# A change to a kernel

A Trainium2 kernel in raw Bass. Each change is traced through the code before it is run; then its result is given, and at the end why.

## The inputs

From the reference program:

~~~python
D_MODEL = 1024
BATCH = 1
SEQ = 256
DEPTH = 1
N_MEM = 256
EPS = 1e-5
NEG = -1e30
BIG = 1e30
N_HEADS_A = 8
N_KV_A = 2
HG_A = N_HEADS_A // N_KV_A
DH_A = 64
CMP_BLOCK = 32
CMP_STRIDE = 16
SUB_PER_CMP = CMP_BLOCK // CMP_STRIDE
SLC_BLOCK = 64
SUB_PER_SLC = SLC_BLOCK // CMP_STRIDE
N_SEL = 16
WINDOW = 512
PHI_HIDDEN = 128
Q_BLOCK = 64
N_HEADS_B = 4
DH_B = 128
CONV_K = 4
CHUNK = 64
NSA_Q = N_HEADS_A * DH_A
NSA_KV = N_KV_A * DH_A
NSA_GATES = 3 * N_HEADS_A
M_INNER = N_HEADS_B * DH_B
IN_COLS = NSA_Q + 6 * NSA_KV + NSA_GATES + 2 * M_INNER + 2 * N_HEADS_B + 2 * D_MODEL
N_HEADS_X = 4
DH_X = D_MODEL // N_HEADS_X
N_EXPERTS = 32
TOP_K = 4
D_FF = D_MODEL
SWIGLU_LIMIT = 7.0
SWIGLU_ALPHA = 1.702
MOE_BLOCK = 256
kernel_name = 'hybrid_nsa_mlstm_moe_block'
~~~

## The kernel

This version passes the check below. Parts that the changes do not touch are left out, as marked.

~~~python
from contextlib import ExitStack
import concourse.bass as bass
from concourse import mybir
F32 = mybir.dt.float32
I32 = mybir.dt.int32
ALU = mybir.AluOpType
ACT = mybir.ActivationFunctionType
AX = mybir.AxisListType
P = 128
T = 256
TT = T // P
D = 1024
C = D // P
EPS = 1e-5
NEG = -1e30
HA, DA = 8, 64
# ... lines 17 to 20 left out
HM, DM = 4, 128
HX = 4
NE, TOPK = 32, 4
SLOTS = 64
MORE = T // SLOTS - 1
NBLK = NE + T * TOPK // SLOTS - 1
# ... lines 27 to 33 left out
GB0 = GA0 + D
# ... lines 35 to 37 left out
SLOT_N = 6
SLOT_W = 4096
PIECES = ["q", "kcvs", "kwg", "xm", "phik", "phiv", "op", "ga0", "ga1", "gb0", "gb1",
# ... lines 41 to 46 left out
EXPERT_PIECES = ["gu0", "gu1", "gu2", "gu3", "dn0", "dn1"]
HEADS = 3
# ... lines 49 to 81 left out
BANKS = 8
ROUTING = [("rt", 4), ("slot", 5), ("pos", 7), ("cnt", 6), ("rank", 7), ("meta", 6), ("blk", 7)]
def placed_groups():
    at, uses = {}, [0] * BANKS
    for name, b in [(name, i % BANKS) for i, name in enumerate(group_order())] + ROUTING:
        at[name] = (b, uses[b])
        uses[b] += 1
    return at
AT = placed_groups()
YB = 0
GBK, UBK, XBK, ZBK = 4, 5, 6, 7
def program(nc, A, out):
    ctx = ExitStack()
    with ctx:
        def sb(name, shape, dt=F32):
            return ctx.enter_context(nc.sbuf_tensor(name, shape, dt))
        def sem(name):
            return ctx.enter_context(nc.semaphore(name))
        ps = ctx.enter_context(nc.psum_tensor("ps", [P, BANKS, 512], F32))
        ring = sb("ring", [P, SLOT_N, SLOT_W])
        r_x = sb("r_x", [P, TT * D])
        r_odd = [sb(f"r_odd{j}", [P, SLOT_W]) for j in range(HEADS)]
        r_at, r_mem = r_odd[0][:, 0:TT * D], r_odd[0][:, TT * D:SLOT_W]
        r_tp, r_hT = r_odd[1][:, 0:2 * HM * T], r_odd[1][:, 2 * HM * T:SLOT_W]
# ... lines 106 to 131 left out
        def small(n):
            small_at[0] += n
            assert small_at[0] <= 512
            return sm[:, small_at[0] - n:small_at[0]]
        ss, msq, std, rstd = small(8), small(8), small(8), small(8)
        rmaskc = small(2 * CW).rearrange("p (t j) -> p t j", t=TT)
        mmaskc = small(2 * CW).rearrange("p (t j) -> p t j", t=TT)
        gates = small(TT * 3 * HA).rearrange("p (t h b) -> p t h b", t=TT, b=3)
        kcT = small(2 * CW).rearrange("p (g j) -> p g j", g=2)
        bif = small(2)
        cmcol = small(16).rearrange("p (k t h) -> p k t h", k=2, t=TT)
        emcol = small(8).rearrange("p (t h) -> p t h", t=TT)
        nmax = small(4)
        rsum = small(4)
        rinv = small(4)
        fac = small(4)
        cst = small(16)
        den = small(4)
        hsum = small(8)
        hst = small(8)
        brow = small(NE)
        cst2 = small(16)
        lnm = small(8)
# ... lines 155 to 160 stand in the diff
        mem_tok = r_mem.rearrange("p (t d) -> p t d", t=TT)
        vx = mem_tok
        xs = r_xs.rearrange("p (t d) -> p t d", t=TT)
        mqk = r_xs.rearrange("p (h k t) -> p h k t", h=HM, k=2)
        hT = r_hT.rearrange("p (c t) -> p c t", c=C)
        memT = r_memT[:].rearrange("p (c t) -> p c t", c=C)
        oxT = memT
# ... lines 168 to 193 left out
        junk = {"mix": r_hT, "mem": r_memT, "x": r_xs, "ffn": r_xs}
# ... lines 195 to 220 left out
        iota_s = r_q[:, 256:256 + 2 * SLOTS]
        cur = r_q[:, 400:400 + SLOTS]
        bgu_rows = r_ga[:, 0:512]
        bdn_rows = r_so[0:NE, :]
        gfin = r_xmc[:, 0:D]
        odd_slot = [r.rearrange("p (k n) -> p k n", k=2) for r in r_odd]
        x_rows = r_x[:].rearrange("p (t j q k) -> p t j k q", t=TT, j=4, k=2)
        gain_ffn = gain2.unsqueeze(2).broadcast_to([P, C, SLOTS])
        gain_half = [gain2[:, 4 * q:4 * q + 4].unsqueeze(2).broadcast_to([P, 4, 2 * SLOTS]) for q in range(2)]
        xg = r_memT[:].rearrange("p (b c s) -> p b c s", b=2, c=C)
# ... lines 231 to 233 left out
        y_slot = r_kx[:, 1024:1536]
# ... lines 235 to 237 left out
        loaded = [sem(f"loaded{i}") for i in range(SLOT_N)]
        freed = [sem(f"freed{i}") for i in range(SLOT_N)]
        filled = [sem(f"filled{i}") for i in range(BANKS)]
        drained = [sem(f"drained{i}") for i in range(BANKS)]
        vrow_clear, vec_loaded, gmix_loaded = sem("vrow_clear"), sem("vec_loaded"), sem("gmix_loaded")
        x_loaded, mem_loaded = sem("x_loaded"), sem("mem_loaded")
        small_loaded, wm_loaded, x_again, wr_loaded = sem("small_loaded"), sem("wm_loaded"), sem("x_again"), sem("wr_loaded")
        late_loaded, gfin_loaded = sem("late_loaded"), sem("gfin_loaded")
        odd_loaded = [sem(f"odd_loaded{j}") for j in range(HEADS)]
        odd_freed = [sem(f"odd_freed{j}") for j in range(HEADS)]
        consts, p_chain = sem("consts"), sem("p_chain")
        v_chain, a_chain = sem("v_chain"), sem("a_chain")
        sq_done, msq_ready = sem("sq_done"), sem("msq_ready")
        std_ready, xs_ready = sem("std_ready"), sem("xs_ready")
        gate_e, blk_ready, gelu_in = sem("gate_e"), sem("blk_ready"), sem("gelu_in")
        gelu_e, gelu_done = sem("gelu_e"), sem("gelu_done")
        fabs_ready, softp_ready = sem("fabs_ready"), sem("softp_ready")
        rows_ready, em_done = sem("rows_ready"), sem("em_done")
        conv_ready, silu_e, xc_ready = sem("conv_ready"), sem("silu_e"), sem("xc_ready")
        cm_in, cm_e, cm_done = sem("cm_in"), sem("cm_e"), sem("cm_done")
        s_max, s_exp = sem("s_max"), sem("s_exp")
        s_fac, s_prob = sem("s_fac"), sem("s_prob")
        dm_e, var_ready, lstd_ready = sem("dm_e"), sem("var_ready"), sem("lstd_ready")
        hn_ready, merged_ready = sem("hn_ready"), sem("merged_ready")
        cx_max, cx_inv, cx_prob = sem("cx_max"), sem("cx_inv"), sem("cx_prob")
        r_top, r_exp, r_gate = sem("r_top"), sem("r_exp"), sem("r_gate")
        r_ovf, r_sel = sem("r_ovf"), sem("r_sel")
        place_ready, placeg_ready = sem("place_ready"), sem("placeg_ready")
        gathered, xg_ready = sem("gathered"), sem("xg_ready")
# ... lines 267 to 274 stand in the diff
        for n, name in enumerate(PIECES):
            s = n % SLOT_N
            dmas[s] += DMAS.get(name, 1)
            slot_of[name], need[name] = s, 16 * dmas[s]
        eslot = {name: (len(PIECES) + j) % SLOT_N for j, name in enumerate(EXPERT_PIECES)}
        def bank(name):
            return ps[:, AT[name][0], :]
# ... lines 282 to 287 left out
        def is_block(i, n):
            return isinstance(i, int) and i == n
        def wslot(name, rows_, width):
            return ring[:, slot_of[name], 0:rows_ * width].rearrange("p (c n) -> p c n", c=rows_)
# ... lines 292 to 294 left out
        gu_dram = A["w_gu"].rearrange("l e (j p k) n -> (l e) j p k n", k=2, p=P)
        dn_dram = A["w_down"].rearrange("l e (j p k) n -> (l e) j p k n", k=4, p=P)
        more = slice(NE, NE + 16)
        block = ctx.enter_context(nc.Block())
        @block.sync
        def _(sp):
            sp.dma_start(gmix, A["g_mix"][0].rearrange("(c p) -> c p", p=P)).then_inc(gmix_loaded, 16)
            x_dram = A["x"][0].rearrange("(t p) d -> p t d", p=P)
            for t in range(TT):
                sp.dma_start(x_tok[:, t], x_dram[:, t]).then_inc(x_loaded, 16)
            def piece(name):
                s = slot_of[name]
                n = PIECES.index(name)
                if n >= SLOT_N:
                    filled_of(sp, LAST_USE[PIECES[n - SLOT_N]])
# ... lines 310 to 319 left out
                elif name in ("phik", "phiv"):
                    w = wslot(name, CMP_BLOCK, P)
                    src = A["w_phi1_" + name[-1]][0].rearrange("(s d) n -> d s n", d=DA)
                    pairs = [(w[g * DA:(g + 1) * DA], src) for g in range(2)]
# ... lines 324 to 328 left out
                elif name == "ua":
                    pairs = [(wslot(name, PAIRS, D), A["w_up_a"][0].rearrange("(c p) n -> p c n", p=P))]
                elif name == "ub":
                    pairs = [(wslot(name, HM, D), A["w_up_b"][0].rearrange("(c p) n -> p c n", p=P))]
                else:
                    src = {"kx": "w_k_x", "vx": "w_v_x", "om": "w_o_mix", "qx": "w_q_x", "ox": "w_o_x"}[name[:2]]
                    a = 512 * int(name[2])
                    pairs = [(w8, cols(A[src], a, a + 512))]
                for dst, src in pairs:
                    sp.dma_start(dst, src).then_inc(loaded[s], 16)
            piece("q")
            m_dram = A["mem"][0].rearrange("(t p) d -> p t d", p=P)
            for t in range(TT):
                sp.dma_start(mem_tok[:, t], m_dram[:, t]).then_inc(mem_loaded, 16)
            sp.wait_ge(vrow_clear, 1)
            for name, r, n in (("g_x", R_X, C), ("g_mem", R_MEM, C), ("g_ffn", R_FFN, C),
                               ("b_conv", R_BC, HM), ("mh_gain", R_GAIN, HM), ("skip_m", R_SKIP, HM)):
                sp.dma_start(vrow[r:r + n, :], A[name][0].rearrange("(c p) -> c p", p=P)).then_inc(vec_loaded, 16)
            sp.dma_start(vrow[R_WC:R_WC + 4 * HM, :], A["w_conv"][0].rearrange("r (c p) -> (r c) p", p=P))\
                .then_inc(vec_loaded, 16)
            for r, name in ((R_PEK, "pe_cmp_k"), (R_PEV, "pe_cmp_v")):
                for g in range(2):
                    sp.dma_start(vrow[r:r + CMP_BLOCK, g * DA:(g + 1) * DA], A[name][0]).then_inc(vec_loaded, 16)
            for name in ("kcvs", "kwg", "xm"):
                piece(name)
            sp.wait_ge(consts, 1)
            sp.dma_start(bif[0:HM, 0:1], A["b_i"][0].rearrange("(h a) -> h a", a=1)).then_inc(small_loaded, 16)
            sp.dma_start(bif[0:HM, 1:2], A["b_f"][0].rearrange("(h a) -> h a", a=1)).then_inc(small_loaded, 16)
            sp.dma_start(w2[:, 0], A["w_phi2_k"][0]).then_inc(small_loaded, 16)
            sp.dma_start(w2[:, 1], A["w_phi2_v"][0]).then_inc(small_loaded, 16)
            sp.dma_start(brow, A["b_router"].partition_broadcast(P)[:, 0]).then_inc(small_loaded, 16)
            for k, name in enumerate(("w_q_m", "w_k_m", "w_v_m")):
                sp.dma_start(wm[:, k], A[name][0].rearrange("h d e -> d h e")).then_inc(wm_loaded, 16)
            for name in PIECES[4:]:
                piece(name)
            def expert_piece(e, j):
                name = EXPERT_PIECES[j]
                s = eslot[name]
                if j < 4:
                    dst, src = ring[:, s].rearrange("p (k n) -> p k n", k=2), gu_dram[e, j]
                else:
                    dst, src = ring[:, s].rearrange("p (k n) -> p k n", k=4), dn_dram[e, j - 4]
                sp.dma_start(dst, src).then_inc(loaded[s], 16)
            def first_block(part):
                for j in part:
                    filled_of(sp, LAST_USE[PIECES[len(PIECES) + j - SLOT_N]])
                    expert_piece(0, j)
            def odd_half(e, j, k):
                sp.dma_start(odd_slot[j][:, k], gu_dram[e, j][:, k]).then_inc(odd_loaded[j], 16)
            def odd_heads(p):
                for j in range(HEADS):
                    sp.wait_ge(odd_freed[j], p)
                    sp.dma_start(odd_slot[j], gu_dram[p * 2 + 1, j]).then_inc(odd_loaded[j], 16)
            def even_heads(p):
                for j in range(HEADS):
                    sp.wait_ge(freed[eslot[EXPERT_PIECES[j]]], p)
                    expert_piece(p * 2, j)
            def others(i):
                for j in range(HEADS, 6):
                    sp.wait_ge(freed[eslot[EXPERT_PIECES[j]]], i)
                    expert_piece(i, j)
            first_block(range(2))
            filled_of(sp, "pv3")
            odd_half(1, 0, 0)
            filled_of(sp, "ub3")
            odd_half(1, 2, 0)
            first_block(range(2, 4))
            filled_of(sp, "ox3")
# ... lines 397 to 399 left out
            sp.wait_ge(sq_done, 8)
            odd_half(1, 2, 1)
            filled_of(sp, "rt")
            odd_half(1, 1, 1)
            even_heads(1)
            others(1)
            for p in (1, 2):
                odd_heads(p)
                others(p * 2)
                even_heads(p + 1)
                others(p * 2 + 1)
            with sp.Fori(3, NE // 2 - 1) as p:
                others(p * 2)
# ... lines 413 to 421 stand in the diff
                with sp.Fori(NE, nblk) as i:
                    e = sp.value_load(cnt_i[0:1, bass.ds(i - (NE - 1), 1)], min_val=0, max_val=NE - 1)
                    for j in range(6):
# ... lines 425 to 433 stand in the diff
            def link(ins):
                count[0] += 1
                ins.then_inc(p_chain, 1)
                pool.wait_ge(p_chain, count[0])
            pool.memset(vrow[:], 0.0).then_inc(vrow_clear, 1)
            pool.memset(hid_rows, 0.0)
            link(pool.memset(ident[:], 0.0))
# ... lines 441 to 460 left out
            pool.dma_start(x_tok, A["x"][0].rearrange("(t p) d -> p t d", p=P)).then_inc(x_again, 16)
# ... lines 462 to 473 left out
            pool.iota(iota_s, pattern=[[0, 2], [1, SLOTS]], base=0, channel_multiplier=0, allow_small_or_imprecise_dtypes=True)
# ... lines 475 to 482 left out
            pool.dma_start(gfin, A["g_final"].rearrange("(a d) -> a d", a=1).partition_broadcast(P))\
                .then_inc(gfin_loaded, 16)
        @block.scalar
        def _(act):
            count = [0]
            def link(ins):
                count[0] += 1
                ins.then_inc(a_chain, 1)
                act.wait_ge(a_chain, count[0])
            def squares(n, name, src, prefix=None):
                for t in range(TT):
# ... lines 494 to 496 left out
                    nc.scalar.activation(junk[name][:, t * D:(t + 1) * D], src[:, t], ACT.Square,
                                         accum_out=ss[:, 2 * n + t:2 * n + t + 1]).then_inc(sq_done, 1)
                act.wait_ge(msq_ready, n + 1)
                nc.scalar.activation(std[:, 2 * n:2 * n + 2], msq[:, 2 * n:2 * n + 2], ACT.Sqrt).then_inc(std_ready, 1)
            def gained(name, dst, g0, n):
                filled_of(act, name)
                b, _ = AT[name]
                for j in range(2):
                    last = nc.scalar.activation(dst[:, 2 * n + j], bank(name)[:, j * T:(j + 1) * T], ACT.Copy,
                                                scale=vT[:, g0 + 2 * n + j:g0 + 2 * n + j + 1])
                last.then_inc(drained[b], 1)
            def copy(name, dst, src, func=ACT.Copy, **kw):
                filled_of(act, name)
                nc.scalar.activation(dst, src, func, **kw).then_inc(drained[AT[name][0]], 1)
            def square_root_table():
                nc.scalar.activation(warm, warm, ACT.Sqrt)
            act.wait_ge(consts, 1)
            square_root_table()
            act.wait_ge(x_loaded, 32)
            squares(0, "mix", x_tok)
# ... lines 517 to 525 left out
            for half in range(2):
                for g in range(2):
                    nc.scalar.activation(kskw[half * DA:(half + 1) * DA, 1, g], bank("kwvw")[g * DA:(g + 1) * DA, 0:T],
                                         ACT.Copy)
            nc.scalar.activation(vsvw[:, 1], bank("kwvw")[:, T:2 * T].rearrange("p (t e) -> p t e", t=TT), ACT.Copy)\
                .then_inc(drained[AT["kwvw"][0]], 1)
            drained_of(act, "gn")
            nc.scalar.activation(gates[:].rearrange("p t h b -> p (t h b)"),
                                 gates[:].rearrange("p t h b -> p (t h b)"), ACT.Tanh, scale=0.5).then_inc(gate_e, 1)
            copy("xm0", xm[:, 0:2], bank("xm0").rearrange("p (c t) -> p c t", c=2))
            act.wait_ge(fabs_ready, 1)
            link(nc.scalar.activation(rows[:, 3], rows[:, 2], ACT.Exp, scale=-1.0))
            nc.scalar.activation(rows[:, 3], rows[:, 3], ACT.Ln, bias=1.0).then_inc(softp_ready, 1)
            act.wait_ge(conv_ready, 1)
            nc.scalar.activation(r_xc, r_tmp, ACT.Tanh, scale=0.5).then_inc(silu_e, 1)
# ... lines 541 to 543 left out
            copy("op0", so[:, 0], bank("op0"), ACT.Tanh, scale=0.5)
            act.wait_ge(gelu_in, 1)
            nc.scalar.activation(hid2, hid2, ACT.Tanh, scale=0.7978845608028654).then_inc(gelu_e, 1)
            copy("op1", so[:, 1], bank("op1"), ACT.Tanh, scale=0.5)
# ... lines 548 to 550 left out
            nc.scalar.activation(emcol, cmcol[:, 1], ACT.Exp, scale=-1.0).then_inc(em_done, 1)
            def filler(name):
                kind, n = name[:2], int(name[2])
                if kind == "ga":
                    copy(name, sga[:, 2 * n:2 * n + 2], bank(name).rearrange("p (c t) -> p c t", c=2),
                         ACT.Tanh, scale=0.5)
                elif kind == "gb":
                    copy(name, sgb[:, 2 * n:2 * n + 2], bank(name).rearrange("p (c t) -> p c t", c=2),
                         ACT.Tanh, scale=0.5)
                elif kind == "kx":
                    copy(name, kx[:, 2 * n:2 * n + 2], bank(name).rearrange("p (c t) -> p c t", c=2))
            for h in range(HA + 1):
                if h >= 1:
                    copy(f"ta{h - 1}", pT[:, (h - 1) % 2, 0], bank(f"ta{h - 1}"))
                if h < HA:
                    for t in range(TT):
                        act.wait_ge(s_max, 2 * h + t + 1)
                        for b in range(2):
                            last = nc.scalar.activation(pr[:, t, b, 0:P * (t + 1)], pr[:, t, b, 0:P * (t + 1)],
                                                        ACT.Exp, bias=nmax[:, 2 * t + b:2 * t + b + 1],
                                                        accum_out=rsum[:, 2 * t + b:2 * t + b + 1])
# ... lines 572 to 574 left out
                    for t in range(TT):
                        act.wait_ge(s_fac, 2 * h + t + 1)
                        for b in range(2):
                            last = nc.scalar.activation(pr[:, t, b, 0:P * (t + 1)], pr[:, t, b, 0:P * (t + 1)],
                                                        ACT.Copy, scale=fac[:, 2 * t + b:2 * t + b + 1])
                        last.then_inc(s_prob, 1)
                if h == 1:
                    for m in range(HM):
                        filled_of(act, f"mq{m}")
                        nc.scalar.activation(mqk[:, m, 0], bank(f"mq{m}")[:, 0:T], ACT.Copy)
                        nc.scalar.activation(mqk[:, m, 1], bank(f"mq{m}")[:, T:2 * T], ACT.Copy,
                                             scale=float(DM) ** -0.5).then_inc(drained[AT[f"mq{m}"][0]], 1)
                if 2 <= h <= 5:
                    m = h - 2
                    drained_of(act, f"mb{m}")
                    nc.scalar.activation(r_dm[:, (m % 2) * 512:(m % 2) * 512 + 384],
                                         r_dm[:, (m % 2) * 512:(m % 2) * 512 + 384], ACT.Exp,
                                         scale=-1.0).then_inc(dm_e, 1)
                if h == 7:
                    act.wait_ge(var_ready, 1)
                    nc.scalar.activation(hst, lnm, ACT.Sqrt).then_inc(lstd_ready, 1)
# ... lines 596 to 601 left out
            square_root_table()
            squares(2, "x", x_tok, "om")
            copy("qx0", qx[:, 0:2], bank("qx0").rearrange("p (c t) -> p c t", c=2))
            copy("qx1", qx[:, 2:4], bank("qx1").rearrange("p (c t) -> p c t", c=2))
            def cross_exp(h):
                act.wait_ge(cx_max, h + 1)
                for t in range(TT):
                    j = 2 * (h % 2) + t
                    last = nc.scalar.activation(px[h // 2][:, j], bank(f"sx{h}")[:, t * T:(t + 1) * T], ACT.Exp,
                                                bias=nmaxx[:, 2 * h + t:2 * h + t + 1], scale=rs16[:, t:t + 1],
                                                accum_out=rsumx[:, 2 * h + t:2 * h + t + 1])
                last.then_inc(drained[AT[f"sx{h}"][0]], 1)
            def cross_scale(h):
                act.wait_ge(cx_inv, h + 1)
                for t in range(TT):
                    j = 2 * (h % 2) + t
                    last = nc.scalar.activation(px[h // 2][:, j], px[h // 2][:, j], ACT.Copy,
                                                scale=rinvx[:, 2 * h + t:2 * h + t + 1])
# ... lines 620 to 630 left out
            cross_exp(3)
            cross_scale(3)
            for h in range(HX):
                cross_out(h)
            square_root_table()
            squares(3, "ffn", x_tok, "ro")
            act.wait_ge(r_top, 1)
# ... lines 638 to 666 stand in the diff
            def begin(name):
                b, turn = AT[name]
                if turn:
                    pe.wait_ge(drained[b], turn)
                return ps[:, b, :]
            def end(name, ins):
                ins.then_inc(filled[AT[name][0]], 1)
            def weights(name):
                pe.wait_ge(loaded[slot_of[name]], need[name])
            def transpose4(name, src, n):
                o = begin(name)
                for j in range(2):
                    for t in range(TT):
                        last = nc.tensor.transpose(o[:, j * T + t * P:j * T + t * P + P],
                                                   src[:, t, (2 * n + j) * P:(2 * n + j + 1) * P], ident[:])
                end(name, last)
            def feature_group(name, ws, src, kk=C, ready=None):
                o = begin(name)
                for j, w in enumerate(ws):
                    for k in range(kk):
                        if ready and j == 0:
                            ready(k)
                        last = mm(o[:, j * T:(j + 1) * T], w(k), src[:, k, :], start=(k == 0), stop=(k == kk - 1))
                return last
            def token_part(o, w, n, src, t, ready=None):
                for k in range(C):
                    if ready:
                        ready(k)
                    last = mm(o, src[:, k, t * P:(t + 1) * P], w[:, k, 0:n], start=(k == 0), stop=(k == C - 1))
# ... lines 696 to 793 left out
            def filler(name):
# ... lines 795 to 798 left out
                if kind in ("ga", "gb"):
                    src = hT
                else:
                    src = memT
# ... lines 803 to 806 left out
                else:
                    j = 2 * (n % 2)
                    last = feature_group(name, [stationary(w, j), stationary(w, j + 1)], src)
                end(name, last)
            for h in range(HA + 1):
# ... lines 812 to 886 left out
                if h >= 2 and h % 2 == 0:
# ... lines 888 to 893 left out
                    vg = slice(g * DA, (g + 1) * DA)
# ... lines 895 to 912 left out
            for n in range(4):
                w = wslot("ua", PAIRS, D)
# ... lines 915 to 918 left out
                w = wslot("ub", HM, D)
                end(f"ub{n}", feature_group(f"ub{n}", [stationary(w, 2 * n), stationary(w, 2 * n + 1)], ybT, HM))
            def token_group(prefix, piece_name, src, n, t, ready):
                weights(f"{piece_name}{n}")
                name = f"{prefix}{n}_{t}"
                end(name, token_part(begin(name), wslot(f"{piece_name}{n}", C, 512), 512, src, t, ready))
            def project_and_turn(prefix, piece_name, src, turned, ready):
                token_group(prefix, piece_name, src, 0, 0, ready)
                token_group(prefix, piece_name, src, 0, 1, ready)
                token_group(prefix, piece_name, src, 1, 0, ready)
                drained_of(pe, f"{prefix}0_0")
                drained_of(pe, f"{prefix}0_1")
                transpose4(f"{turned}0", x_tok, 0)
                transpose4(f"{turned}1", x_tok, 1)
                token_group(prefix, piece_name, src, 1, 1, ready)
                drained_of(pe, f"{prefix}1_0")
                drained_of(pe, f"{prefix}1_1")
                transpose4(f"{turned}2", x_tok, 2)
                transpose4(f"{turned}3", x_tok, 3)
# ... lines 938 to 990 left out
            for t in range(TT):
                for n in range(2):
                    b = YB + 2 * t + n
                    drained_of(pe, [name for name in AT if AT[name][0] == b][-1])
                    mm(ps[:, b, :], ident[:], x_tok[:, t, n * 512:(n + 1) * 512], start=True, stop=False,
# ... lines 996 to 1002 left out
            def gather_half(buf, q):
                for c in range(4):
                    for t in range(TT):
                        last = mm(ps[:, buf, c * P:(c + 1) * P], x_rows[:, t, 2 * q + c // 2, c % 2],
                                  place[:, t], start=(t == 0), stop=(t == 1))
                last.then_inc(gathered, 1)
            def gather_late():
                for c in range(C):
                    for t in range(TT):
                        last = mm(ps[:, XBK, c * SLOTS:(c + 1) * SLOTS], x_rows[:, t, c // 2, c % 2],
                                  place[:, t, 0:SLOTS], start=(t == 0), stop=(t == 1))
                last.then_inc(gathered, 1)
            def scatter():
                for t in range(TT):
                    for n in range(2):
# ... lines 1018 to 1024 stand in the diff
                              skip_group_check=True)
                return last
            def slots_by_expert():
                o = begin("pos")
                mm(o[0:NE, 0:T], mask[:, 0], strict, start=True, stop=False)
                mm(o[0:NE, P:T], mask[:, 1], strict[:, 0:P], start=False, stop=True)
                for t in range(TT):
# ... lines 1032 to 1053 left out
                    mm(o[:, t * 16:(t + 1) * 16], ones[0:NE, 0:P], blkoff[:, more], start=False, stop=True)
                    last = mm(o[:, (2 + t) * 16:(3 + t) * 16], gateT[:, t * P:(t + 1) * P], blksel[:, more],
                              start=True, stop=True)
                end("blk", last)
            def down_biases():
                drained_of(pe, "cnt")
                for t in range(TT):
# ... lines 1061 to 1066 stand in the diff
                    return lambda k, a: odd_slot[j][:, k, a:a + 512]
                s = eslot[EXPERT_PIECES[j]]
                pe.wait_ge(loaded[s], uses * 16 + (16 * dmas[s] + 16))
                w = ring[:, s].rearrange("p (k n) -> p k n", k=2 if j < 4 else 4)
                return lambda k, a: w[:, k, a:a + 512]
            def biases():
                for b in range(2):
                    for n in range(2):
                        q = 2 * b + n
                        mm(ps[n * SLOTS:(n + 1) * SLOTS, GBK + b, :], cur[q * NE:(q + 1) * NE, :],
                           bgu_rows[q * NE:(q + 1) * NE, :], start=True, stop=False, skip_group_check=True)
            def gate_up(xs_, i, heads_used, odd, after):
# ... lines 1079 to 1084 stand in the diff
                    last.then_inc(odd_freed[j] if odd and j < HEADS else freed[eslot[EXPERT_PIECES[j]]], 1)
                    after(j)
            def turn_places():
                for t in range(TT):
                    last = nc.tensor.transpose(ps[:, GBK, t * P:(t + 1) * P], placeg[:, t], ident[:])
                last.then_inc(pt_done, 1)
            def turn_hidden():
                for c in range(4):
                    last = nc.tensor.transpose(ps[:, ZBK, c * P:(c + 1) * P], hact_rows[:, c], ident[:])
                last.then_inc(ht_done, 1)
            def down(i, odd):
# ... lines 1096 to 1101 stand in the diff
            def tables(j):
                if j == 0:
                    slots_by_expert()
                    gates_and_counts()
                elif j == 1:
                    further_ranks()
                elif j == 2:
# ... lines 1109 to 1113 left out
            def expert_block(i, pair, buf, odd, with_tables=False):
                pe.wait_ge(xg_ready, pair * 2 + 2)
                if with_tables:
                    pe.wait_ge(yslot_ready, i)
                gate_up(lambda kk: xg[:, buf, kk, odd * SLOTS:(odd + 1) * SLOTS], i, pair, odd,
                        tables if with_tables else lambda j: None)
                if not is_block(i, 0):
                    pe.wait_ge(yslot_ready, i)
# ... lines 1122 to 1126 left out
                if not (is_block(i, NE - 2) or is_block(i, NE - 1)):
                    pe.wait_ge(place_ready, pair + 2)
                    pe.wait_ge(xg_ready, i + 2)
                    gather_half(XBK, odd)
                pe.wait_ge(h_ready, i + 1)
                turn_hidden()
                if not is_block(i, NE - 1):
                    pe.wait_ge(cur_ready, i + 2)
                    pe.wait_ge(scat_ready, i + 1)
                    biases()
                pe.wait_ge(hT_ready, i + 1)
                down(i, odd)
            def late_block(i):
                pe.wait_ge(place_ready, i - (NE // 2 - 1))
                gather_late()
                pe.wait_ge(cur_ready, i + 1)
                biases()
                pe.wait_ge(xg_ready, i + 1)
                gate_up(lambda kk: xg[:, 0, kk, 0:SLOTS], i, i - NE // 2, False, lambda j: None)
                pe.wait_ge(placeg_ready, i + 1)
                pe.wait_ge(g_limited, i + 1)
                turn_places()
                pe.wait_ge(h_ready, i + 1)
                turn_hidden()
                pe.wait_ge(hT_ready, i + 1)
                down(i, False)
                pe.wait_ge(yslot_ready, i + 1)
                pe.wait_ge(scat_ready, i + 1)
                scatter()
            def four_blocks(n, tables_in=None):
                for e in range(4):
                    expert_block(n * 4 + e, n * 2 + e // 2, e // 2, e % 2, e == tables_in)
            for name in group_order()[-BANKS:]:
                if AT[name][0] in (XBK, ZBK):
                    drained_of(pe, name)
            drained_of(pe, "rt")
# ... lines 1163 to 1165 left out
            gather_half(ZBK, 1)
            pe.wait_ge(late_loaded, 16 * 6)
            pe.wait_ge(cur_ready, 1)
            biases()
            four_blocks(0)
            with pe.Fori(1, 6) as n:
                four_blocks(n)
            four_blocks(6, 0)
            four_blocks(7)
            pe.wait_ge(yslot_ready, NE)
            pe.wait_ge(scat_ready, NE)
            scatter()
            nblk = pe.value_load(cnt_i[0:1, 0:1], min_val=NE, max_val=NBLK)
            with pe.If(nblk > NE):
                with pe.Fori(NE, nblk) as i:
                    late_block(i)
        @block.vector
        def _(dve):
            count = [0]
            V = nc.vector
            def link(ins):
                count[0] += 1
                ins.then_inc(v_chain, 1)
                dve.wait_ge(v_chain, count[0])
            def drain(name, ins):
                ins.then_inc(drained[AT[name][0]], 1)
            def norm(n, src, dst):
                dve.wait_ge(sq_done, 2 * n + 2)
                V.tensor_scalar(msq[:, 2 * n:2 * n + 2], ss[:, 2 * n:2 * n + 2], 1.0 / D, EPS, ALU.mult, ALU.add)\
                    .then_inc(msq_ready, 1)
                dve.wait_ge(std_ready, n + 1)
                link(V.reciprocal(rstd[:, 2 * n:2 * n + 2], std[:, 2 * n:2 * n + 2]))
                for t in range(TT if dst is not None else 0):
                    V.tensor_scalar(dst[:, t], src[:, t], rstd[:, 2 * n + t:2 * n + t + 1], None, ALU.mult)\
                        .then_inc(xs_ready, 1)
            def gained(name, dst, g0, n):
                filled_of(dve, name)
                g = vT[:, g0 + 2 * n:g0 + 2 * n + 2].unsqueeze(2).broadcast_to([P, 2, T])
                drain(name, V.tensor_tensor(dst[:, 2 * n:2 * n + 2],
# ... lines 1205 to 1210 left out
            norm(0, x_tok, xs)
# ... lines 1212 to 1310 left out
            link(V.reciprocal(cst, cst))
# ... lines 1312 to 1329 left out
            for h in range(HA + 1):
# ... lines 1331 to 1335 left out
                if h < HA:
# ... lines 1337 to 1348 left out
                    for t in range(TT):
                        dve.wait_ge(s_exp, 2 * h + t + 1)
                        link(V.reciprocal(rinv[:, 2 * t:2 * t + 2], rsum[:, 2 * t:2 * t + 2]))
# ... lines 1352 to 1357 left out
                if 3 <= h <= 6:
# ... lines 1359 to 1366 left out
                    link(V.reciprocal(den[:, 2:4], den[:, 0:2]))
                    for t in range(TT):
                        last = V.scalar_tensor_tensor(out=hs[:, t, m], in0=num[:, t, 0:DM],
                                                      scalar=den[:, 2 + t:3 + t], in1=so[:, t, m * DM:(m + 1) * DM],
                                                      op0=ALU.mult, op1=ALU.mult,
                                                      accum_out=hsum[:, t * HM + m:t * HM + m + 1])
# ... lines 1373 to 1390 left out
                if h == 6:
# ... lines 1392 to 1399 left out
                    V.tensor_scalar(lnm, lnm, 1.0 / DM, EPS, ALU.mult, ALU.add).then_inc(var_ready, 1)
# ... lines 1401 to 1429 left out
            def residual(prefix, n, t, scale):
# ... lines 1431 to 1433 left out
                drain(name, V.scalar_tensor_tensor(out=xv, in0=bank(name), scalar=scale, in1=xv, op0=ALU.mult,
                                                   op1=ALU.add))
            def residual_and_turned(prefix, scale, turned, g0):
                for n, t in ((0, 0), (0, 1), (1, 0)):
                    residual(prefix, n, t, scale)
                gained(f"{turned}0", hT, g0, 0)
                gained(f"{turned}1", hT, g0, 1)
                residual(prefix, 1, 1, scale)
# ... lines 1442 to 1446 left out
            link(V.tensor_scalar(rs16, rstd[:, 4:6], float(2 * P) ** -0.5, None, ALU.mult))
            def cross_max(h):
                name = f"sx{h}"
                j = slice(2 * h, 2 * h + 2)
# ... lines 1451 to 1454 left out
            def cross_inv(h):
                drained_of(dve, f"sx{h}")
                V.reciprocal(rinvx[:, 2 * h:2 * h + 2], rsumx[:, 2 * h:2 * h + 2]).then_inc(cx_inv, 1)
# ... lines 1458 to 1477 left out
            for t in range(TT):
                last = V.scalar_tensor_tensor(out=lg[:, t], in0=bank("rt")[:, t * NE:(t + 1) * NE],
                                              scalar=rstd[:, 6 + t:7 + t], in1=brow, op0=ALU.mult, op1=ALU.add)
# ... lines 1481 to 1503 left out
            link(V.reciprocal(gsum[:, 2:4], gsum[:, 0:2]))
# ... lines 1505 to 1514 left out
            def pick_expert(i):
                V.tensor_copy(cur, blksel4[:, bass.ds(i, 1)].broadcast_to([P, SLOTS])).then_inc(cur_ready, 1)
            def find_slots(i, experts):
                for e in range(experts):
                    for t in range(TT):
                        last = V.tensor_scalar(place[:, t, e * SLOTS:(e + 1) * SLOTS], iota_s[:, 0:SLOTS],
                                               pos_b[:, t, bass.ds(i + e, 1)], rstd[:, 6 + t:7 + t],
                                               ALU.is_equal, ALU.mult)
                last.then_inc(place_ready, 1)
            def take_half(n, bank_, buf, q):
                dve.wait_ge(gathered, n + 1)
                V.tensor_tensor(xg[:, buf, 4 * q:4 * q + 4], ps[:, bank_, :].rearrange("p (c s) -> p c s", c=4),
                                gain_half[q], ALU.mult).then_inc(xg_ready, 1)
            def take_late(i):
                dve.wait_ge(gathered, i + 1)
                V.tensor_tensor(xg[:, 0, :, 0:SLOTS], ps[:, XBK, :].rearrange("p (c s) -> p c s", c=C), gain_ffn,
                                ALU.mult).then_inc(xg_ready, 1)
            def further_blocks():
# ... lines 1533 to 1541 left out
                for c in range(MORE):
                    last = V.tensor_scalar(ovf[:, c:c + 1], cnt, float(SLOTS * (c + 1)), None, ALU.is_gt)
# ... lines 1544 to 1557 left out
                link(V.tensor_scalar(blkoff[:, more], sel3[:, 0], -float(SLOTS), None, ALU.mult))
                link(V.scalar_tensor_tensor(out=blkoff[:, more], in0=sel3[:, 1], scalar=-float(2 * SLOTS),
                                            in1=blkoff[:, more], op0=ALU.mult, op1=ALU.add))
                V.scalar_tensor_tensor(out=blkoff[:, more], in0=sel3[:, 2], scalar=-float(3 * SLOTS),
# ... lines 1562 to 1575 left out
            def hidden(i):
                dve.wait_ge(freed[eslot["gu3"]], i + 1)
                V.tensor_scalar(gact, ps[:, GBK, :], 7.0, None, ALU.min).then_inc(g_limited, 1)
                V.tensor_scalar(uact, ps[:, UBK, :], -7.0, 7.0, ALU.max, ALU.min).then_inc(g_chain, 1)
# ... lines 1580 to 1586 left out
            def hidden_turned(i):
                dve.wait_ge(ht_done, i + 1)
                V.tensor_copy(hactT.rearrange("p c n s -> p (c n s)"), ps[:, ZBK, :]).then_inc(hT_ready, 1)
            def block_steps(i, buf, odd, with_tables=False):
                if not is_block(i, 0):
                    dve.wait_ge(scat_ready, i)
                places_with_gates(i)
                if not odd and not is_block(i, NE - 2):
                    find_slots(i + 2, 2)
                if with_tables:
                    further_blocks()
                hidden(i)
                if not is_block(i, NE - 1):
                    pick_expert(i + 1)
                if not (is_block(i, NE - 2) or is_block(i, NE - 1)):
                    take_half(i + 2, XBK, 1 - buf, odd)
                hidden_turned(i)
# ... lines 1604 to 1611 left out
            def four_blocks(n, tables_in=None):
                for e in range(4):
                    block_steps(n * 4 + e, e // 2, e % 2, e == tables_in)
            find_slots(0, 2)
            pick_expert(0)
            dve.wait_ge(late_loaded, 16 * 6)
            take_half(0, XBK, 0, 0)
            take_half(1, ZBK, 0, 1)
            four_blocks(0)
            with dve.Fori(1, 6) as n:
# ... lines 1622 to 1642 stand in the diff
        "w_gu", "b_gu", "w_down", "b_down", "g_final"]
def kernel(**inputs):
    import numpy as _np
    import concourse.bacc as _bacc
    from concourse import mybir as _mybir
    from concourse.bass_utils import run_bass_kernel_spmd as _run
    nc = _bacc.Bacc("TRN2", target_bir_lowering=False, num_devices=1)
# ... lines 1650 to 1654 left out
    out = nc.dram_tensor("out_0_dram", (1, T, D), F32, kind="ExternalOutput").ap()
# ... lines 1656 to 1658 left out
~~~

## The check

Each version is built for the chip and then run in the instruction-level simulator with its race detector on. The run must end, and the outputs must be finite and agree with the reference within bounds. A version can fail by a data race, a semaphore race, a deadlock, NaN or inf, wrong values, a read of memory that it has not written, or a refusal by the build. The simulator fills memory that was never written with NaN and refuses most reads of bytes that still belong to an earlier tile. The race detector takes semaphore waits and drains, with what follows from them, as order. Queue order serves between TensorE's matmuls and transposes, except in the row-tile case below; on another engine it does not order a compute instruction's write after an earlier compute instruction's read, whatever the distance. It also counts as data races, when nothing orders them, two engines on one PSUM bank and 32-partition quadrant, reads included; two matmuls from different row tiles of one tiling mode into one bank and quadrant; and two Pool instructions in which different Q7 cores both read or both write the same 16 partitions, the cores being counted from each operand's start partition. A wait on an engine's compute instruction covers its earlier compute instructions. Most reads of SBUF or PSUM bytes last written under another tensor's name are refused, padding included.

## Change 1, to the kernel above

~~~diff
--- before.py
+++ after.py
@@ -155,6 +155,7 @@
         warm = small(1)
         nmaxx, rsumx, rinvx, rs16 = small(8), small(8), small(8), small(2)
         iota_p = small(2)
+        eps_col = small(1)
         gain2 = small(C)
         x_tok = r_x[:].rearrange("p (t d) -> p t d", t=TT)
         pT = r_x[:].rearrange("p (b k n) -> p b k n", b=2, k=2)
@@ -267,8 +268,9 @@
         g_limited, sig_done, h_ready = sem("g_limited"), sem("sig_done"), sem("h_ready")
         cur_ready, ht_done, hT_ready, g_chain = sem("cur_ready"), sem("ht_done"), sem("hT_ready"), sem("g_chain")
         pt_done, scat_ready = sem("pt_done"), sem("scat_ready")
-        yslot_ready, scattered = sem("yslot_ready"), sem("scattered")
-        fin_sq, fin_v, fin_std = sem("fin_sq"), sem("fin_v"), sem("fin_std")
+        yslot_ready, scattered = sem("yslot_ready"), [sem(f"scattered{t}") for t in range(TT)]
+        rest_loaded = [sem(f"rest_loaded{j}") for j in range(6 - HEADS)]
+        eps_ready, fin_std, fin_rstd = sem("eps_ready"), sem("fin_std"), sem("fin_rstd")
         out_ready, out_sem = sem("out_ready"), sem("out_sem")
         slot_of, need = {}, {}
         dmas = [0] * SLOT_N
@@ -413,9 +415,18 @@
                 odd_heads(p)
                 others(p * 2 + 1)
                 even_heads(p + 1)
+            def last_others():
+                for j in range(HEADS, 6):
+                    s = eslot[EXPERT_PIECES[j]]
+                    sp.wait_ge(freed[s], NE - 1)
+                    n = 2 if j < 4 else 4
+                    dst = ring[:, s].rearrange("p (k n) -> p k n", k=n)
+                    src = gu_dram[NE - 1, j] if j < 4 else dn_dram[NE - 1, j - 4]
+                    sp.dma_start(dst[:, 0:n // 2], src[:, 0:n // 2]).then_inc(loaded[s], 16)
+                    sp.dma_start(dst[:, n // 2:n], src[:, n // 2:n]).then_inc(rest_loaded[j - HEADS], 16)
             others(NE - 2)
             odd_heads(NE // 2 - 1)
-            others(NE - 1)
+            last_others()
             drained_of(sp, "meta")
             nblk = sp.value_load(cnt_i[0:1, 0:1], min_val=NE, max_val=NBLK)
             with sp.If(nblk > NE):
@@ -425,9 +436,11 @@
                         sp.wait_ge(freed[eslot[EXPERT_PIECES[j]]], i - NE // 2 if j < HEADS else i)
                         expert_piece(e, j)
             for t in range(TT):
-                sp.wait_ge(out_ready, t + 1)
-                sp.dma_start(out[0, t * P:(t + 1) * P], x_tok[:, t]).then_inc(out_sem, 16)
-            sp.wait_ge(out_sem, 16 * TT)
+                for n in range(2):
+                    part = slice(n * 512, (n + 1) * 512)
+                    sp.wait_ge(out_ready, 2 * t + n + 1)
+                    sp.dma_start(out[0, t * P:(t + 1) * P, part], x_tok[:, t, part]).then_inc(out_sem, 16)
+            sp.wait_ge(out_sem, 16 * 2 * TT)
         @block.gpsimd
         def _(pool):
             count = [0]
@@ -638,29 +651,33 @@
             for t in range(TT):
                 last = nc.scalar.activation(gexp[:, t], lg[:, t], ACT.Exp, bias=negtop[:, t:t + 1])
             last.then_inc(r_exp, 1)
-            def block_steps(i):
+            def block_steps(i, last=False):
                 act.wait_ge(g_limited, i + 1)
                 nc.scalar.activation(sig, gact, ACT.Sigmoid, scale=1.702).then_inc(sig_done, 1)
                 act.wait_ge(pt_done, i + 1)
                 nc.scalar.activation(scat, ps[:, GBK, 0:T], ACT.Copy).then_inc(scat_ready, 1)
+                if last:
+                    square_root_table()
                 act.wait_ge(freed[eslot["dn1"]], i + 1)
                 nc.scalar.activation(y_slot, ps[:, ZBK, :], ACT.Copy).then_inc(yslot_ready, 1)
             block_steps(0)
-            with act.Fori(1, NE) as i:
+            with act.Fori(1, NE - 1) as i:
                 block_steps(i)
+            block_steps(NE - 1, True)
             drained_of(act, "meta")
             nblk = act.value_load(cnt_i[0:1, 0:1], min_val=NE, max_val=NBLK)
             with act.If(nblk > NE):
                 with act.Fori(NE, nblk) as i:
                     block_steps(i)
-            square_root_table()
-            act.wait_ge(scattered, nblk)
-            for t in range(TT):
-                nc.scalar.activation(r_hT[:, t * D:(t + 1) * D],
-                                     ps[:, YB + 2 * t:YB + 2 * t + 2, :].rearrange("p b n -> p (b n)"), ACT.Square,
-                                     accum_out=ss[:, t:t + 1]).then_inc(fin_sq, 1)
-            act.wait_ge(fin_v, 1)
-            nc.scalar.activation(std[:, 0:2], msq[:, 0:2], ACT.Sqrt).then_inc(fin_std, 1)
+                square_root_table()
+            act.wait_ge(eps_ready, 1)
+            for t in range(TT):
+                act.wait_ge(scattered[t], nblk)
+                link(nc.scalar.activation(r_hT[:, t * D:(t + 1) * D],
+                                          ps[:, YB + 2 * t:YB + 2 * t + 2, :].rearrange("p b n -> p (b n)"), ACT.Square,
+                                          accum_out=ss[:, t:t + 1]))
+                nc.scalar.activation(std[:, t:t + 1], ss[:, t:t + 1], ACT.Sqrt, scale=1.0 / D,
+                                     bias=eps_col).then_inc(fin_std, 1)
         @block.tensor
         def _(pe):
             mm = nc.tensor.matmul
@@ -1018,7 +1035,7 @@
                         half = slice(n * SLOTS, (n + 1) * SLOTS)
                         last = mm(ps[:, YB + 2 * t + n, :], scat[half, t * P:(t + 1) * P], y_slot[half, :],
                                   start=False, stop=False, skip_group_check=True)
-                last.then_inc(scattered, 1)
+                    last.then_inc(scattered[t], 1)
             def halves(bk, stationary_, moving, start, stop):
                 for n in range(2):
                     last = mm(ps[n * SLOTS:(n + 1) * SLOTS, bk, :], stationary_, moving(n), start=start, stop=stop,
@@ -1061,6 +1078,9 @@
                     for n in range(2):
                         mm(ps[:, YB + 2 * t + n, :], gateT[:, t * P:(t + 1) * P], bdn_rows[:, n * 512:(n + 1) * 512],
                            start=False, stop=False, skip_group_check=True)
+            def second_half(j, i):
+                if is_block(i, NE - 1) and j >= HEADS:
+                    pe.wait_ge(rest_loaded[j - HEADS], 16)
             def piece_rows(j, uses, odd):
                 if odd and j < HEADS:
                     pe.wait_ge(odd_loaded[j], uses * 16 + 32)
@@ -1079,6 +1099,8 @@
                 for j in range(4):
                     w = piece_rows(j, heads_used if j < HEADS else i, odd)
                     for k in range(2):
+                        if k == 1:
+                            second_half(j, i)
                         kk = 2 * j + k
                         for b in range(2):
                             last = halves(GBK + b, xs_(kk), lambda n: w(k, b * D + n * 512), False, kk == 7)
@@ -1096,6 +1118,8 @@
                 for j in range(2):
                     w = piece_rows(4 + j, i, odd)
                     for k in range(4):
+                        if k == 2:
+                            second_half(4 + j, i)
                         last = halves(ZBK, hactT[:, k, j], lambda n: w(k, n * 512), j == 0 and k == 0,
                                       j == 1 and k == 3)
                     last.then_inc(freed[eslot[EXPERT_PIECES[4 + j]]], 1)
@@ -1622,21 +1646,21 @@
                 four_blocks(n)
             four_blocks(6, 0)
             four_blocks(7)
+            V.memset(eps_col, EPS).then_inc(eps_ready, 1)
             dve.wait_ge(scat_ready, NE)
             nblk = dve.value_load(cnt_i[0:1, 0:1], min_val=NE, max_val=NBLK)
             with dve.If(nblk > NE):
                 with dve.Fori(NE, nblk) as i:
                     late_steps(i)
-            dve.wait_ge(fin_sq, 2)
             dve.wait_ge(gfin_loaded, 16)
-            V.tensor_scalar(msq[:, 0:2], ss[:, 0:2], 1.0 / D, EPS, ALU.mult, ALU.add).then_inc(fin_v, 1)
-            dve.wait_ge(fin_std, 1)
-            V.reciprocal(rstd[:, 0:2], std[:, 0:2]).then_inc(fin_v, 1)
-            dve.wait_ge(fin_v, 2)
-            for t in range(TT):
-                V.scalar_tensor_tensor(out=x_tok[:, t], in0=ps[:, YB + 2 * t:YB + 2 * t + 2, :]
-                                       .rearrange("p b n -> p (b n)"), scalar=rstd[:, t:t + 1], in1=gfin,
-                                       op0=ALU.mult, op1=ALU.mult).then_inc(out_ready, 1)
+            for t in range(TT):
+                dve.wait_ge(fin_std, t + 1)
+                V.reciprocal(rstd[:, t:t + 1], std[:, t:t + 1]).then_inc(fin_rstd, 1)
+                dve.wait_ge(fin_rstd, t + 1)
+                for n in range(2):
+                    part = slice(n * 512, (n + 1) * 512)
+                    V.scalar_tensor_tensor(out=x_tok[:, t, part], in0=ps[:, YB + 2 * t + n, :], scalar=rstd[:, t:t + 1],
+                                           in1=gfin[:, part], op0=ALU.mult, op1=ALU.mult).then_inc(out_ready, 1)
 _INS = ["x", "mem", "g_mix", "w_in", "pe_cmp_k", "pe_cmp_v", "w_phi1_k", "w_phi2_k", "w_phi1_v", "w_phi2_v",
         "w_conv", "b_conv", "w_q_m", "w_k_m", "w_v_m", "b_i", "b_f", "mh_gain", "skip_m", "w_up_a", "w_up_b",
         "w_o_mix", "g_x", "g_mem", "w_q_x", "w_k_x", "w_v_x", "w_o_x", "g_ffn", "w_router", "b_router",
~~~

### Trace

1. Hunks in order.
 - `eps_col = small(1)`: one column before `gain2`.
 - Semaphores: `scattered` becomes a list of two. `rest_loaded` (three), `eps_ready` and `fin_rstd` are new; `fin_sq` and `fin_v` go.
 - Sync: `last_others()` splits pieces 3 to 5 of expert 31 into two DMAs each. The output becomes four DMAs, with `out_sem` at 64.
 - Scalar: block 31 is peeled, with `square_root_table()` inside. The tail works per `t`, with Sqrt taking `scale=1.0 / D, bias=eps_col`.
 - Tensor: `last.then_inc(scattered[t], 1)` per token tile, and `second_half` waits in `gate_up` and `down`.
 - Vector: a memset of `eps_col`, then a tail per `t` and per 512 columns.

2. Space in `sm`. The printed `small` calls without the CW ones give 32+48+2+16+8+16+16+4+8+8+32+16+8+1+26+2+8 = 251 columns, and there are 6·CW more. CW is not printed, but one compressed block per stride of 16 over 256 tokens makes it about 16, so about 347 becomes 348 of 512. `gain2` moves by one fp32 word, which stays on an element boundary. The semaphores gain a net five names, and the printed list is below the 256 on the core, of which some are reserved.

3. Split loads: does each half meet the reader that needs it? For j=3, `n = 2`: `dst[:, 0:1]` goes to `loaded[s]` and `dst[:, 1:2]` to `rest_loaded[0]`. In `gate_up`, k=0 reads `w[:, 0, ...]` after `piece_rows`, and at k=1 `second_half(3, 31)` waits for `rest_loaded[0]` at 16. For j=4 and j=5, `n = 4`: rows 0:2 come first, 2:4 second. `down` calls `second_half(4 + j, i)` at k==2, which waits on `rest_loaded[1]` and `rest_loaded[2]`. The indices match, and each new semaphore has exactly one DMA, so 16 means that half has landed.

4. Does the wait fire at the right block? `four_blocks(7)` passes Python `7 * 4 + 3 = 31`, so `is_block(31, NE - 1)` holds. Blocks in `pe.Fori(1, 6)` carry a register and give False, which suits them because `others` still loads whole pieces. For j < HEADS the guard is False. Block 30 is an int, but not 31.

5. Counts on `loaded`. Block 31 needs `31 * 16 + 16 * dmas[s] + 16`. The first half supplies that last 16, as the whole piece did before. A late block i=32 needs 16 more, issued by `expert_piece(e, j)` after `freed` reaches 32 for j ≥ 3. That `freed` increment sits on a matmul behind the `rest_loaded` wait, so the late DMA cannot overtake the second half of expert 31. The overwrite of expert 30's rows is behind `sp.wait_ge(freed[s], NE - 1)`, stated once before both DMAs.

6. Cyclic wait on the sync queue? `last_others` waits for `freed` at 31 in the order 3, 4, 5, the same values as `others(31)`. All six DMAs are issued without needing block 31 to finish. No cycle is added.

7. Scatter. Each call adds one to `scattered[0]` and one to `scattered[1]`, where formerly it added one to `scattered`. Totals are therefore nblk each. The calls for blocks 1 to 31 inside `expert_block` lie in left-out lines, but the same function body is used. Does the increment on (t=0, n=1) cover (t=0, n=0), which reads the other half of the rows? The Trainium skill (TensorE: Matmul & The Clock Gate) says matmuls start and end in program order, and a wait covers earlier instructions of that engine. Both banks of t=0 are complete.

8. PSUM sharing. After `scattered[0]`, ScalarE reads banks 0 and 1 while TensorE may write banks 2 and 3. After `fin_std` 1, VectorE reads banks 0 and 1 while ScalarE may read 2 and 3. The Trainium skill (PSUM — Partial Sum Buffer) makes bank × quadrant the unit of collision; these sets are disjoint. For t=1, VectorE reads 2 and 3 only after `fin_std` 2, which follows the linked Square.

9. ScalarE loop: block 0, `Fori(1, 31)` for 1 to 30, then 31. `g_limited` is awaited at 32, `pt_done` at 32, `freed[dn1]` at 32. No block is lost or doubled. The warm Sqrt precedes the last `y_slot` copy; Copy is in every table set, as the Trainium skill (ScalarE: Activation LUTs) states. If late blocks run, Sigmoid may displace the set, and a second `square_root_table()` follows them inside the If.

10. Two writes of `warm` from block 31 on in the late case: are they ordered? TensorE waits for `yslot_ready` at 32, an increment on an instruction behind the first warm Sqrt. It then runs block 32, and VectorE's `g_limited` 33 follows `freed[gu3]` 33. ScalarE waits for that, so the chain returns to it before the second warm Sqrt. Without late blocks there is only the one in block 31.

11. ScalarE tail, t=0: Square writes `ss[:, 0]`, and `link` raises `a_chain` and waits for it before Sqrt reads the value. `link` is called only outside dynamic loops here, so its Python count stays exact. Sqrt computes sqrt(ss/1024 + 1e-5), the former `msq` arithmetic. Its bias is a [P, 1] fp32 SBUF operand, legal there. `eps_col` is written by `V.memset(eps_col, EPS)` and awaited through `eps_ready`; no printed line writes that column otherwise.

12. Scratch `r_hT` overlaps `odd_slot[1]`. Expert 31's last read of it is in `gate_up`, before `down` and before the final scatter, so `scattered[0]` covers it. In late blocks `gate_up` uses `odd=False`. The Square of t=0 may thus write there while the t=1 scatter still runs, since scatter reads only `scat` and `y_slot`.

13. Removed waits on VectorE: `fin_sq` 2, `fin_std` 1, `fin_v` 2. Their replacement at t is `fin_std` t+1, then `fin_rstd` t+1 around the reciprocal. `std[:, 0]` can be read while ScalarE writes `std[:, 1]`: different bytes. `gfin_loaded` is kept.

14. Early write of `x_tok[:, 0]`: might a gather still read it? All gathers, late ones included, precede the final scatter on TensorE, and `fin_std` 1 descends from `scattered[0]` at nblk. The opening identity matmuls are earlier still. The operation has one PSUM input and one SBUF tensor input, within the VectorE rule.

15. Output: VectorE raises `out_ready` to 1, 2, 3, 4 in the order (0,0), (0,1), (1,0), (1,1), and sync waits for `2 * t + n + 1`. The DMA of one half overlaps VectorE writing another half, on disjoint columns. Four DMAs add 64, and the final wait is 16·2·2 = 64, a full sum, so sharing one semaphore loses nothing.

16. Weighing: the riskiest new access is ScalarE's read of banks 0 and 1 while TensorE may still scatter into 2 and 3, closed by `last.then_inc(scattered[t], 1)` with `act.wait_ge(scattered[t], nblk)`. The next is the read of a second half, closed by `pe.wait_ge(rest_loaded[j - HEADS], 16)`. No fault was found in the printed lines, so a pass is the forecast; the residue is left-out lines that might name the old `scattered`.

Verdict before the run: it passes the check (chance of passing: 91 in 100).

### Result

The version passed the check. It also gave the right result on a Trainium2 chip.

## Why change 1 passed

A near version failed with a semaphore race:

~~~text
SemaphoreRace: PE (I-3786) waits for semaphore $102 loaded2 >= 592, which can be met by SP (I-306) (incremented it to 592) and also by SP (I-307) (incremented it to 608): on hardware the wait may pass after either.
~~~

From that version to this one (the hunks that bear on the fault; 7 others are left out):

~~~diff
--- before.py
+++ after.py
@@ -270,5 +270,5 @@
         pt_done, scat_ready = sem("pt_done"), sem("scat_ready")
         yslot_ready, scattered = sem("yslot_ready"), [sem(f"scattered{t}") for t in range(TT)]
-        last_rest = sem("last_rest")
+        rest_loaded = [sem(f"rest_loaded{j}") for j in range(6 - HEADS)]
         eps_ready, fin_std, fin_rstd = sem("eps_ready"), sem("fin_std"), sem("fin_rstd")
         out_ready, out_sem = sem("out_ready"), sem("out_sem")
@@ -423,6 +423,6 @@
                     dst = ring[:, s].rearrange("p (k n) -> p k n", k=n)
                     src = gu_dram[NE - 1, j] if j < 4 else dn_dram[NE - 1, j - 4]
-                    for k in (0, n // 2):
-                        sp.dma_start(dst[:, k:k + n // 2], src[:, k:k + n // 2]).then_inc(loaded[s], 16)
+                    sp.dma_start(dst[:, 0:n // 2], src[:, 0:n // 2]).then_inc(loaded[s], 16)
+                    sp.dma_start(dst[:, n // 2:n], src[:, n // 2:n]).then_inc(rest_loaded[j - HEADS], 16)
             others(NE - 2)
             odd_heads(NE // 2 - 1)
@@ -1082,12 +1081,11 @@
             def second_half(j, i):
                 if is_block(i, NE - 1) and j >= HEADS:
-                    s = eslot[EXPERT_PIECES[j]]
-                    pe.wait_ge(loaded[s], 16 * NE + 16 * dmas[s] + 16)
-            def piece_rows(j, uses, odd, halves_ahead=0):
+                    pe.wait_ge(rest_loaded[j - HEADS], 16)
+            def piece_rows(j, uses, odd):
                 if odd and j < HEADS:
                     pe.wait_ge(odd_loaded[j], uses * 16 + 32)
                     return lambda k, a: odd_slot[j][:, k, a:a + 512]
                 s = eslot[EXPERT_PIECES[j]]
-                pe.wait_ge(loaded[s], uses * 16 + (16 * dmas[s] + 16 + 16 * halves_ahead))
+                pe.wait_ge(loaded[s], uses * 16 + (16 * dmas[s] + 16))
                 w = ring[:, s].rearrange("p (k n) -> p k n", k=2 if j < 4 else 4)
                 return lambda k, a: w[:, k, a:a + 512]
~~~

The risky place is the split load of expert 31's pieces 3 to 5. Each half needs a wait that cannot pass before its own DMA has landed. The code gives this: the first half does `.then_inc(loaded[s], 16)`, the second `.then_inc(rest_loaded[j - HEADS], 16)`, and TensorE waits `pe.wait_ge(rest_loaded[j - HEADS], 16)` before k = 1 in `gate_up` and k = 2 in `down`.

The near version sent both halves to `loaded[s]`. `piece_rows` waits for 31 · 16 + 16 · dmas + 16, and the message's 592 makes dmas 5. Its `second_half` wait is then 16 · 32 + 80 + 16 = 608. The message names this pair: I-306 reaching 592 and I-307 reaching 608, both able to meet the wait for 592. Nothing orders the second DMA's increment after the first's or after the wait.

The deciding rule is in the message, and the Trainium skill's page on DMA agrees: with two DMAs in flight on one semaphore, the later one's early engine completions can fill the count before the earlier data has landed. On a chip, TensorE could read stale rows of the first half (not run). Which piece uses `loaded2` is not printed.

The divided tail also holds: `act.wait_ge(scattered[t], nblk)` keeps ScalarE off banks that TensorE still writes.

The trace in hindsight. The forecast was right. Step 3 decided it, with "each new semaphore has exactly one DMA, so 16 means that half has landed"; step 5 adds that `loaded[s]` still receives a single 16 for expert 31. Step 2 is false in "The semaphores gain a net five names": four names (`scattered`, `fin_sq`, `fin_v`, `fin_std`) become eight (two `scattered`, three `rest_loaded`, `eps_ready`, `fin_std`, `fin_rstd`), a net of four. Its column sum of 251 recounts correctly; its total of 347 rests on a guessed CW of 16. Step 7 rests partly on left-out lines, those that hold the calls of `scatter` within `expert_block`; the loop itself is printed. The pass settles for the checker the doubt in step 16 about left-out uses of the old `scattered`, and the space for the added column.

To carry over. When a load is split into two DMAs so that compute can start on the first part, check that no wait for the first part counts on a semaphore that the second DMA also increments, unless that increment is ordered after the wait or after the first DMA's increment.
